# Attention Q and K projections moved to the wide hi/lo split product over two PSUM banks, with the partial sums joined on VectorE

A Trainium2 kernel in raw Bass, reviewed for correctness before it was run.

## The reference

~~~python
import jax
import jax.numpy as jnp
from jax import lax
import numpy as np
D_MODEL = 1024
BATCH = 1
SEQ = 256
DEPTH = 1
ATTN_HEADS = 8
ATTN_HEAD_DIM = 64
ATTN_WIDTH = ATTN_HEADS * ATTN_HEAD_DIM
MOBA_BLOCK = 256
MOBA_TOP_K = 3
Q_BLOCK = 128
MLSTM_HEADS = 4
MLSTM_HEAD_DIM = 128
MLSTM_WIDTH = MLSTM_HEADS * MLSTM_HEAD_DIM
MLSTM_CHUNK = 128
CONV_WIDTH = 4
FFN_HIDDEN = -(-8 * D_MODEL // (3 * 256)) * 256
NORM_EPS = 1e-6
IN_SPLITS = (ATTN_WIDTH, ATTN_WIDTH, ATTN_WIDTH,
             MLSTM_WIDTH, MLSTM_WIDTH, MLSTM_WIDTH, MLSTM_WIDTH,
             MLSTM_HEADS, MLSTM_HEADS, D_MODEL, D_MODEL)
IN_WIDTH = sum(IN_SPLITS)
kernel_name = 'hybrid_moba_mlstm_swiglu'
def rms_norm(x, g):
    xf = x.astype(jnp.float32)
    y = xf * lax.rsqrt(jnp.mean(xf * xf, axis=-1, keepdims=True) + NORM_EPS)
    return (y * g.astype(jnp.float32)).astype(x.dtype)
def to_heads(t, n_heads):
    b, s, w = t.shape
    return t.reshape(b, s, n_heads, w // n_heads).transpose(0, 2, 1, 3)
def from_heads(t):
    b, h, s, d = t.shape
    return t.transpose(0, 2, 1, 3).reshape(b, s, h * d)
def causal_depthwise_conv(x, w):
    width = w.shape[0]
    s = x.shape[1]
    xp = jnp.pad(x, ((0, 0), (width - 1, 0), (0, 0)))
    y = xp[:, 0:s] * w[0]
    for j in range(1, width):
        y = y + xp[:, j:j + s] * w[j]
    return y
def moba_attention(q, k, v, slopes):
    b, h, s, d = q.shape
    n_blk = -(-s // MOBA_BLOCK)
    s_pad = n_blk * MOBA_BLOCK
    pad = ((0, 0), (0, 0), (0, s_pad - s), (0, 0))
    k_pad = jnp.pad(k, pad)
    v_pad = jnp.pad(v, pad)
    k_blk = k_pad.reshape(b, h, n_blk, MOBA_BLOCK, d)
    v_blk = v_pad.reshape(b, h, n_blk, MOBA_BLOCK, d)
    k_mean = jnp.mean(k_blk.astype(jnp.float32), axis=3)
    top_k = min(MOBA_TOP_K, n_blk)
    n_sel = top_k * MOBA_BLOCK
    n_q = s // Q_BLOCK
    q_chunks = jnp.moveaxis(q.reshape(b, h, n_q, Q_BLOCK, d), 2, 0)
    b_ix = jnp.arange(b)[:, None, None, None]
    h_ix = jnp.arange(h)[None, :, None, None]
    blk_ids = jnp.arange(n_blk)
    key_off = jnp.arange(MOBA_BLOCK)
    scale = d ** -0.5
    slope = slopes[None, :, None, None]
    def one_block(args):
        q_i, q_blk = args
        t = q_blk * Q_BLOCK + jnp.arange(Q_BLOCK)
        own = (q_blk * Q_BLOCK) // MOBA_BLOCK
        qf = q_i.astype(jnp.float32)
        gate = jnp.einsum('bhqd,bhnd->bhqn', qf, k_mean)
        gate = jnp.where(blk_ids < own, gate, -jnp.inf)
        _, idx = lax.top_k(gate, top_k)
        k_sel = k_blk[b_ix, h_ix, idx].reshape(b, h, Q_BLOCK, n_sel, d)
        v_sel = v_blk[b_ix, h_ix, idx].reshape(b, h, Q_BLOCK, n_sel, d)
        pos_sel = (idx[..., None] * MOBA_BLOCK + key_off).reshape(b, h, Q_BLOCK, n_sel)
        valid_sel = jnp.repeat(jnp.arange(top_k) < own, MOBA_BLOCK)
        s_sel = jnp.einsum('bhqd,bhqkd->bhqk', qf, k_sel.astype(jnp.float32)) * scale
        s_sel = s_sel - slope * (t[:, None] - pos_sel)
        s_sel = jnp.where(valid_sel, s_sel, -jnp.inf)
        k_own = lax.dynamic_slice_in_dim(k_pad, own * MOBA_BLOCK, MOBA_BLOCK, axis=2)
        v_own = lax.dynamic_slice_in_dim(v_pad, own * MOBA_BLOCK, MOBA_BLOCK, axis=2)
        pos_own = own * MOBA_BLOCK + key_off
        s_own = jnp.einsum('bhqd,bhkd->bhqk', qf, k_own.astype(jnp.float32)) * scale
        s_own = s_own - slope * (t[:, None] - pos_own[None, :])
        s_own = jnp.where(pos_own[None, :] <= t[:, None], s_own, -jnp.inf)
        p = jax.nn.softmax(jnp.concatenate([s_sel, s_own], axis=-1), axis=-1)
        o = (jnp.einsum('bhqk,bhqkd->bhqd', p[..., :n_sel], v_sel.astype(jnp.float32))
             + jnp.einsum('bhqk,bhkd->bhqd', p[..., n_sel:], v_own.astype(jnp.float32)))
        return o.astype(q.dtype)
    out = lax.map(one_block, (q_chunks, jnp.arange(n_q)))
    return jnp.moveaxis(out, 0, 2).reshape(b, h, s, d)
def mlstm_chunkwise(q, k, v, log_i, log_f):
    b, h, s, d = q.shape
    L = MLSTM_CHUNK
    nc = s // L
    def chunks(t):
        return jnp.moveaxis(t.reshape((b, h, nc, L) + t.shape[3:]), 2, 0)
    qf = q.astype(jnp.float32)
    kf = k.astype(jnp.float32) * (d ** -0.5)
    vf = v.astype(jnp.float32)
    bcum = jnp.moveaxis(jnp.cumsum(log_f.reshape(b, h, nc, L), axis=-1), 2, 0)
    causal = jnp.tril(jnp.ones((L, L), dtype=bool))
    def step(carry, xs):
        C, n, m = carry
        qc, kc, vc, ic, bc = xs
        dmat = bc[..., :, None] - bc[..., None, :] + ic[..., None, :]
        dmat = jnp.where(causal, dmat, -jnp.inf)
        inter = bc + m[..., None]
        m_t = jnp.maximum(inter, jnp.max(dmat, axis=-1))
        w_intra = jnp.exp(dmat - m_t[..., None])
        w_inter = jnp.exp(inter - m_t)
        sc = jnp.einsum('bhtd,bhsd->bhts', qc, kc) * w_intra
        num = (w_inter[..., None] * jnp.einsum('bhtd,bhde->bhte', qc, C)
               + jnp.einsum('bhts,bhse->bhte', sc, vc))
        den = w_inter * jnp.einsum('bhtd,bhd->bht', qc, n) + jnp.sum(sc, axis=-1)
        h_out = num / jnp.maximum(jnp.abs(den), jnp.exp(-m_t))[..., None]
        b_last = bc[..., -1]
        g = b_last[..., None] - bc + ic
        m_new = jnp.maximum(b_last + m, jnp.max(g, axis=-1))
        w_s = jnp.exp(g - m_new[..., None])
        decay = jnp.exp(b_last + m - m_new)
        C = decay[..., None, None] * C + jnp.einsum('bhs,bhsd,bhse->bhde', w_s, kc, vc)
        n = decay[..., None] * n + jnp.einsum('bhs,bhsd->bhd', w_s, kc)
        return (C, n, m_new), h_out
    init = (jnp.zeros((b, h, d, d), jnp.float32),
            jnp.zeros((b, h, d), jnp.float32),
            jnp.zeros((b, h), jnp.float32))
    _, hs = lax.scan(step, init, (chunks(qf), chunks(kf), chunks(vf), chunks(log_i), bcum))
    return jnp.moveaxis(hs, 0, 2).reshape(b, h, s, d)
def head_layer_norm(h, g):
    mu = jnp.mean(h, axis=-1, keepdims=True)
    var = jnp.mean(jnp.square(h - mu), axis=-1, keepdims=True)
    nh, dh = h.shape[1], h.shape[3]
    return (h - mu) * lax.rsqrt(var + NORM_EPS) * g.astype(jnp.float32).reshape(nh, dh)[None, :, None, :]
def setup_inputs(seed: int = 0) -> dict:
    key = jax.random.key(seed)
    ks = jax.random.split(key, 16)
    f32 = jnp.float32
    nrm = lambda k, shp: jax.random.normal(k, shp, f32)
    return {
        'x': nrm(ks[0], (BATCH, SEQ, D_MODEL)),
        'mix_norm_g': 1.0 + 0.02 * nrm(ks[1], (DEPTH, D_MODEL)),
        'w_in': nrm(ks[2], (DEPTH, D_MODEL, IN_WIDTH)) * D_MODEL ** -0.5,
        'conv_qk': nrm(ks[3], (DEPTH, CONV_WIDTH, 2 * MLSTM_WIDTH)) * CONV_WIDTH ** -0.5,
        'b_igate': 0.1 * nrm(ks[4], (DEPTH, MLSTM_HEADS)),
        'b_fgate': jnp.linspace(3.0, 6.0, MLSTM_HEADS, dtype=f32)[None, :] + 0.1 * nrm(ks[5], (DEPTH, MLSTM_HEADS)),
        'mlstm_norm_g': 1.0 + 0.02 * nrm(ks[6], (DEPTH, MLSTM_WIDTH)),
        'w_out_attn': nrm(ks[7], (DEPTH, ATTN_WIDTH, D_MODEL)) * ATTN_WIDTH ** -0.5,
        'w_out_mlstm': nrm(ks[8], (DEPTH, MLSTM_WIDTH, D_MODEL)) * MLSTM_WIDTH ** -0.5,
        'w_o': nrm(ks[9], (DEPTH, D_MODEL, D_MODEL)) * D_MODEL ** -0.5,
        'ffn_norm_g': 1.0 + 0.02 * nrm(ks[10], (DEPTH, D_MODEL)),
        'w_ffn_gate': nrm(ks[11], (DEPTH, D_MODEL, FFN_HIDDEN)) * D_MODEL ** -0.5,
        'w_ffn_up': nrm(ks[12], (DEPTH, D_MODEL, FFN_HIDDEN)) * D_MODEL ** -0.5,
        'w_ffn_down': nrm(ks[13], (DEPTH, FFN_HIDDEN, D_MODEL)) * FFN_HIDDEN ** -0.5,
        'final_norm_g': 1.0 + 0.02 * nrm(ks[14], (D_MODEL,)),
    }
def reference(x, mix_norm_g, w_in, conv_qk, b_igate, b_fgate, mlstm_norm_g,
              w_out_attn, w_out_mlstm, w_o, ffn_norm_g, w_ffn_gate, w_ffn_up,
              w_ffn_down, final_norm_g):
    f32 = jnp.float32
    slopes = jnp.exp2(-8.0 * jnp.arange(1, ATTN_HEADS + 1, dtype=f32) / ATTN_HEADS)
    split_points = np.cumsum(IN_SPLITS)[:-1].tolist()
    for layer in range(DEPTH):
        h = rms_norm(x, mix_norm_g[layer])
        proj = h @ w_in[layer]
        (q_a, k_a, v_a, q_m, k_m, v_m, o_m, i_m, f_m, g_a, g_m) = jnp.split(proj, split_points, axis=-1)
        y_a = from_heads(moba_attention(to_heads(q_a, ATTN_HEADS), to_heads(k_a, ATTN_HEADS),
                                        to_heads(v_a, ATTN_HEADS), slopes))
        qk_m = jax.nn.silu(causal_depthwise_conv(jnp.concatenate([q_m, k_m], axis=-1), conv_qk[layer]))
        q_m, k_m = jnp.split(qk_m, 2, axis=-1)
        log_i = (i_m.astype(f32) + b_igate[layer].astype(f32)).transpose(0, 2, 1)
        log_f = jax.nn.log_sigmoid(f_m.astype(f32) + b_fgate[layer].astype(f32)).transpose(0, 2, 1)
        h_m = mlstm_chunkwise(to_heads(q_m, MLSTM_HEADS), to_heads(k_m, MLSTM_HEADS),
                              to_heads(v_m, MLSTM_HEADS), log_i, log_f)
        h_m = h_m * jax.nn.sigmoid(to_heads(o_m, MLSTM_HEADS).astype(f32))
        y_m = from_heads(head_layer_norm(h_m, mlstm_norm_g[layer])).astype(x.dtype)
        merged = (jax.nn.sigmoid(g_a) * (y_a @ w_out_attn[layer])
                  + jax.nn.sigmoid(g_m) * (y_m @ w_out_mlstm[layer]))
        x = x + merged @ w_o[layer]
        h = rms_norm(x, ffn_norm_g[layer])
        x = x + (jax.nn.silu(h @ w_ffn_gate[layer]) * (h @ w_ffn_up[layer])) @ w_ffn_down[layer]
    return rms_norm(x, final_norm_g)
_drawn_inputs = setup_inputs
def setup_inputs(seed=0):
    import zlib
    import numpy as np
    out = dict(_drawn_inputs(seed))
    spreads = {}
    factors = {'mix_norm_g': 2.738,
     'b_igate': 64.0,
     'mlstm_norm_g': 5.43,
     'ffn_norm_g': 4.402,
     'final_norm_g': 8.265}
    for name, (base, spread) in spreads.items():
        noise = np.random.default_rng([zlib.crc32(name.encode()), seed]).standard_normal(out[name].shape)
        drawn = base * np.exp(spread * noise) if base else spread * noise
        out[name] = jnp.asarray(drawn.astype(out[name].dtype))
    for name, factor in factors.items():
        out[name] = (out[name] * factor).astype(out[name].dtype)
    return out
~~~

## The kernel before

This version passed the check below.

Parts that the change does not touch are left out, as marked.

~~~python
from contextlib import ExitStack
import concourse.bass as bass
from concourse import mybir
ALU = mybir.AluOpType
ACT = mybir.ActivationFunctionType
F32 = mybir.dt.float32
F32R = mybir.dt.float32r
BF16 = mybir.dt.bfloat16
P = 128
S = 256
T = S // P
D = 1024
KT = D // P
H_A, D_A = 8, 64
H_M, D_M = 4, 128
W_A, W_M = H_A * D_A, H_M * D_M
CONV = 4
F = 2816
EPS = 1e-6
MASKED = -1e30
LOWEST = -3.0e38
Q_A, K_A, V_A = 0, W_A, 2 * W_A
Q_M = 3 * W_A
K_M, V_M, O_M = Q_M + W_M, Q_M + 2 * W_M, Q_M + 3 * W_M
I_M = Q_M + 4 * W_M
G_A = I_M + 2 * H_M
G_M = G_A + D
CH = 2048
RAW = 3
RING = 6
BLOCKS = [Q_M, K_M, Q_A, K_A, V_A, V_M, O_M, G_A, G_A + 512, G_M, G_M + 512]
FEATURE_MAJOR = 4
GATES = 7
NB = len(BLOCKS)
C_OUT = 2 * NB
C_WO = C_OUT + 4
C_FFN = C_WO + 4
FG = F // 256
FIRST = 0
HALVES = (slice(0, D // 2), slice(D // 2, D))
WARM = 32
AHEAD = 4
def slot_of(c):
    return c % RING
def build(nc, x, mix_norm_g, w_in, conv_qk, b_igate, b_fgate, mlstm_norm_g, w_out_attn,
# ... lines 46 to 55 left out
    with ExitStack() as ctx:
        def sb(name, shape, dt=F32):
            return ctx.enter_context(nc.sbuf_tensor(name, shape, dt))
        def sem(name):
            return ctx.enter_context(nc.semaphore(name))
# ... lines 61 to 120 left out
        pp = ctx.enter_context(nc.psum_tensor("pp", [P, 4, 512], F32))
        pa = ctx.enter_context(nc.psum_tensor("pa", [P, 4, 512], F32))
# ... lines 123 to 132 left out
        lo_ready = sem("lo_ready")
        chunk_used = sem("chunk_used")
        ones_set = sem("ones_set")
        pool_step = sem("pool_step")
# ... lines 137 to 139 left out
        sel_r_set = sem("sel_r_set")
        mrow_hi_set = sem("mrow_hi_set")
        mrow_lo_set = sem("mrow_lo_set")
        alibi_set = sem("alibi_set")
        sumsq_done = sem("sumsq_done")
        rstd_done = sem("rstd_done")
        normed = sem("normed")
        squares_warm = sem("squares_warm")
        first_half_loaded = sem("first_half_loaded")
        first_half_hi = sem("first_half_hi")
        first_half_lo = sem("first_half_lo")
        vec_turned = sem("vec_turned")
        vcol_set = sem("vcol_set")
        turned = sem("turned")
        hT_hi_set = sem("hT_hi_set")
        hT_lo_set = sem("hT_lo_set")
        wif_hi_set = sem("wif_hi_set")
        wif_lo_set = sem("wif_lo_set")
        wif_padded = sem("wif_padded")
        tile0_done = sem("tile0_done")
        proj_free = [sem(f"proj_free{s}") for s in range(2)]
        tap3_done = sem("tap3_done")
        conv_step = sem("conv_step")
        silu_done = sem("silu_done")
        gates_done = sem("gates_done")
        gate_rows_set = sem("gate_rows_set")
        log_done = sem("log_done")
        exp1_done = sem("exp1_done")
        scans_done = sem("scans_done")
        exp_m_done = sem("exp_m_done")
        cols_turned = sem("cols_turned")
        m_spread = sem("m_spread")
        rcol_set = sem("rcol_set")
        w_exp_done = sem("w_exp_done")
        w_masked = sem("w_masked")
        qk_m_done = sem("qk_m_done")
        w_ready = sem("w_ready")
        v_ml_set = sem("v_ml_set")
        scores_done = sem("scores_done")
        scores_read = sem("scores_read")
        nsmax_set = sem("nsmax_set")
        exp_done = sem("exp_done")
        prob_ready = sem("prob_ready")
        prob_turned = sem("prob_turned")
        pT_set = sem("pT_set")
        pv_done = sem("pv_done")
        ya_hi_set = sem("ya_hi_set")
        ya_lo_set = sem("ya_lo_set")
        num_done = sem("num_done")
# ... lines 189 to 284 left out
        def _(pool):
# ... lines 286 to 332 left out
            for lo in (0, 256):
                part = wm[:, :, lo:lo + 128]
                nc.gpsimd.affine_select(out=part, in_=part, compare_op=ALU.is_ge, fill=0.0, base=0,
                                        pattern=[[0, H_M], [1, 128]], channel_multiplier=-1
                                        ).then_inc(w_masked, 1)
            pool.wait_ge(var_set, H_M)
            link(nc.gpsimd.tensor_scalar(lnv[:, :], mv[:, :, 1], EPS, None, ALU.add))
            nc.gpsimd.tensor_tensor(lnr[:, :], lnv[:, :], minus_half[:, :], ALU.pow).then_inc(lnr_set, 1)
            for n in range(2, 6):
                rsqrt(n)
        @block.scalar
        def _(act):
            def split_hi(c):
                act.wait_ge(chunk_loaded[c % RAW], 16 * (c // RAW + 1))
                if c >= RING:
                    act.wait_ge(chunk_used, c - RING + 1)
                nc.scalar.activation(w_hi[:, slot_of(c), :], w_raw[:, c % RAW, :], ACT.Copy).then_inc(hi_ready, 1)
            def square(n, h, wait, value):
                act.wait_ge(wait, value)
                if n:
                    act.wait_ge(sumsq_done, 2 * n + h - 1)
                half = slice(512 * h, 512 * (h + 1))
                nc.scalar.activation(o_sb[:, half], x_t[:, n % 2, half], ACT.Square, scale=D ** -0.5,
                                     accum_out=sumsq[:, 2 * n + h:2 * n + h + 1]).then_inc(sumsq_done, 1)
            def turn_hi(e, t, banks, which=(0, 1)):
                for b in which:
                    act.wait_ge(turned, 2 * e + b + 1)
                    nc.scalar.activation(hT_hi[:, 4 * b:4 * b + 4, t * P:(t + 1) * P],
                                         banks[b].rearrange("p (k n) -> p k n", k=4), ACT.Copy).then_inc(hT_hi_set, 1)
            def tap3(c):
                b, h = divmod(c, 2)
                act.wait_ge(chunk_used, c + 1)
                if c == 0:
                    act.wait_ge(vcol_set, 1)
                for f in range(2):
                    ft = 4 * b + 2 * h + f
                    col = 4 + 3 * 8 + ft
                    ins = nc.scalar.activation(qk_m[:, ft, :], pp[:, 2 * (b % 2) + h, f * S:(f + 1) * S],
                                               ACT.Copy, scale=vcol[:, col:col + 1])
                ins.then_inc(tap3_done, 1)
            def copy_qk(c):
                b, h = divmod(c, 2)
                act.wait_ge(chunk_used, c + 1)
                ft = 4 * (b - 2) + 2 * h
                nc.scalar.activation(qk_a[:, ft:ft + 2, :],
                                     pp[:, 2 * (b % 2) + h, :].rearrange("p (f n) -> p f n", f=2),
                                     ACT.Copy).then_inc(proj_free[b % 2], 1)
            def read_gate(c):
                b, h = divmod(c, 2)
                act.wait_ge(chunk_used, c + 1)
                n = 2 * ((b - GATES) % 2) + h
                nc.scalar.activation((region_a, region_b)[(b - GATES) // 2][:, 512 * n:512 * (n + 1)],
                                     pp[:, 2 * (b % 2) + h, :], ACT.Sigmoid).then_inc(proj_free[b % 2], 1)
            def merged_hi(j):
                act.wait_ge(merged, j + 1)
                nc.scalar.activation(hT_hi[:, 2 * j:2 * j + 2, :], qk_m[:, 2 * j:2 * j + 2, :], ACT.Copy
                                     ).then_inc(m_hi_set, 1)
            def read_block(b, dst, func):
                for t in range(T):
                    if t == 0:
                        act.wait_ge(tile0_done, b - FEATURE_MAJOR + 1)
                    else:
                        act.wait_ge(chunk_used, 2 * b + 2)
                    nc.scalar.activation(dst(t), pp[:, 2 * (b % 2) + t, :], func).then_inc(proj_free[b % 2], 1)
            def softmax_exp(p):
                act.wait_ge(nsmax_set, p + 1)
                for e in range(2):
                    for lo, hi, q in ((0, 128, 0), (128, 384, 1)):
                        n = 4 * p + 2 * e + q
                        part = prob[:, p % 2, e, lo:hi]
                        ins = nc.scalar.activation(part, part, ACT.Exp, bias=nsmax[:, n:n + 1],
                                                   scale=D_A ** -0.5, accum_out=ssum[:, n:n + 1])
                ins.then_inc(exp_done, 1)
            def copy_pT(p):
                act.wait_ge(prob_turned, p + 1)
                if p:
                    act.wait_ge(pv_done, p)
                else:
                    act.wait_ge(m_spread, 1)
                for e in range(2):
                    ins = nc.scalar.activation(pT[:, e, :], pa[:, 2 + e, 0:384], ACT.Copy)
                ins.then_inc(pT_set, 1)
            def ya_hi(p):
                act.wait_ge(pv_done, p + 1)
                nc.scalar.activation(yT_hi[:, p, :], pa[:, 0, 0:S], ACT.Copy).then_inc(ya_hi_set, 1)
            act.wait_ge(squares_warm, 1)
            nc.scalar.activation(sinv[:, 0:8], minus_half[:, :], ACT.Square)
# ... lines 420 to 423 left out
            act.wait_ge(first_half_loaded, 16)
            nc.scalar.activation(w_hi[:, 0, 0:CH // 2], w_raw[:, 0, 0:CH // 2], ACT.Copy).then_inc(first_half_hi, 1)
            turn_hi(0, 0, (pa[:, 0, :], pa[:, 1, :]), (1,))
            turn_hi(1, 1, (pp[:, 2, :], pp[:, 3, :]))
            act.wait_ge(chunk_loaded[0], 16)
            nc.scalar.activation(w_hi[:, 0, CH // 2:CH], w_raw[:, 0, CH // 2:CH], ACT.Copy).then_inc(hi_ready, 1)
            for c in range(1, AHEAD):
                split_hi(c)
                if c == 2:
                    act.wait_ge(wif_padded, 2)
                    nc.scalar.activation(wif[:, :, 0:36], wif_pad, ACT.Copy).then_inc(wif_hi_set, 1)
                    nc.scalar.activation(wif[:, :, 36:64], wif_pad[:, :, 4:32], ACT.Copy).then_inc(wif_hi_set, 1)
            for c in range(C_OUT):
                if c == 1:
                    act.wait_ge(sel_set, 1)
                    nc.scalar.activation(sel_r, sel, ACT.Copy).then_inc(sel_r_set, 1)
                    nc.scalar.activation(m_rows, sel[:, 0:S], ACT.Copy, scale=0.0).then_inc(sel_r_set, 1)
                if c == 2:
                    act.wait_ge(gate_rows_set, 1)
# ... lines 443 to 445 left out
                if c == 3:
                    act.wait_ge(scans_done, 1)
                    nc.scalar.activation(m_rows[0:H_M, :], row_m, ACT.Copy).then_inc(mrow_hi_set, 1)
                    nc.scalar.activation(row_e, row_e, ACT.Exp, scale=-1.0).then_inc(exp_m_done, 1)
                if c in (4, 5):
                    for n in ((0, 1, 2), (3,))[c - 4]:
                        act.wait_ge(conv_step, 6 * (n + 1))
                        nc.scalar.activation(qk_m[:, 2 * n:2 * n + 2, :], qk_m[:, 2 * n:2 * n + 2, :],
                                             ACT.Silu).then_inc(silu_done, 1)
# ... lines 455 to 521 left out
            split_hi(C_FFN + 5)
            act.wait_ge(chunk_used, C_FFN + 2)
            nc.scalar.activation(hid[:, 0, :].rearrange("p (t n) -> p t n", t=T), pa[:, 2:4, 0:256], ACT.Silu
                                 ).then_inc(silu_f_done, 1)
# ... lines 526 to 530 left out
            def hidden(i, g):
                def two(ap):
                    return ap[:, g % 2, :].rearrange("p (f n) -> p f n", f=2)
                act.wait_ge(chunk_used, i * 6 + (C_FFN + 3 * g))
                if i is not FIRST:
                    act.wait_ge(a_lo_set, i * 2 + (g - 1))
                nc.scalar.activation(two(hid), pa[:, 0:2, S:2 * S], ACT.Copy).then_inc(gate_rest, 1)
                act.wait_ge(chunk_used, i * 6 + (C_FFN + 3 * g + 1))
                nc.scalar.activation(two(up_sum), pa[:, 2:4, S:2 * S], ACT.Copy).then_inc(up_rest, 1)
                act.wait_ge(gate_summed, i * 2 + g)
                nc.scalar.activation(hid[:, g % 2, :], hid[:, g % 2, :], ACT.Silu).then_inc(silu_f_done, 1)
                act.wait_ge(prod_done, i * 2 + g + 1)
                if i is not FIRST:
                    act.wait_ge(chunk_used, i * 6 + (C_FFN + 3 * g - 1))
                nc.scalar.activation(yT_hi[:, 2 * (g % 2):2 * (g % 2) + 2, :],
                                     hid[:, g % 2, :].rearrange("p (f n) -> p f n", f=2), ACT.Copy
                                     ).then_inc(a_hi_set, 1)
            hidden(FIRST, 1)
            with act.Fori(1, (FG - 1) // 2) as i:
                for j in range(2):
                    c = C_FFN + 2 + 3 * j
                    for r in range(3):
                        act.wait_ge(chunk_loaded[(c + r) % RAW], i * 32 + 16 * ((c + r) // RAW + 1))
                        act.wait_ge(chunk_used, i * 6 + (c + r - RING + 1))
                        nc.scalar.activation(w_hi[:, slot_of(c + r), :], w_raw[:, (c + r) % RAW, :], ACT.Copy
                                             ).then_inc(hi_ready, 1)
# ... lines 557 to 563 left out
            act.wait_ge(rstd_done, 5)
            nc.scalar.activation(rb_t[:, 0, HALVES[0]], rb_t[:, 0, HALVES[0]], ACT.Copy, scale=rstd[:, 4:5]
                                 ).then_inc(out00_ready, 1)
            square(5, 1, x3_ready, 4)
            act.wait_ge(gained, 2)
            act.wait_ge(rstd_done, 6)
            nc.scalar.activation(rb_t[:, 1, HALVES[1]], rb_t[:, 1, HALVES[1]], ACT.Copy, scale=rstd[:, 5:6]
                                 ).then_inc(out11_ready, 1)
            act.wait_ge(out11_ready, 1)
            act.dma_start(out_d[:, 1, HALVES[1]], rb_t[:, 1, HALVES[1]]).then_inc(stored, 16)
        @block.vector
        def _(dve):
# ... lines 576 to 580 left out
            def split_lo(c):
                dve.wait_ge(hi_ready, c + 1)
                nc.vector.tensor_tensor(w_lo[:, slot_of(c), :], w_raw[:, c % RAW, :],
                                        w_hi[:, slot_of(c), :].bitcast(F32), ALU.subtract).then_inc(lo_ready, 1)
            def turn_lo(e, t, banks):
                for b, bank in enumerate(banks):
                    dve.wait_ge(hT_hi_set, 2 * e + b + 1)
                    part = (slice(None), slice(4 * b, 4 * b + 4), slice(t * P, (t + 1) * P))
                    nc.vector.tensor_tensor(hT_lo[part], bank.rearrange("p (k n) -> p k n", k=4),
                                            hT_hi[part].bitcast(F32), ALU.subtract).then_inc(hT_lo_set, 1)
            def conv(c):
                b, h = divmod(c, 2)
                dve.wait_ge(tap3_done, c + 1)
                for s in range(1, CONV):
                    for f in range(2):
                        ft = 4 * b + 2 * h + f
                        col = 4 + (CONV - 1 - s) * 8 + ft
                        n = 6 * c + 2 * (s - 1) + f
                        if s > 1:
                            dve.wait_ge(conv_step, n - 1)
                        ins = nc.vector.scalar_tensor_tensor(
                            out=qk_m[:, ft, s:S], in0=pp[:, 2 * (b % 2) + h, f * S:(f + 1) * S - s],
                            scalar=vcol[:, col:col + 1], in1=qk_m[:, ft, s:S], op0=ALU.mult, op1=ALU.add)
                        ins.then_inc(conv_step, 1)
            def score_w(h):
                dve.wait_ge(qk_m_done, h + 1)
                if h == 0:
                    dve.wait_ge(w_masked, 2)
                nc.vector.scalar_tensor_tensor(out=wm[:, h, :], in0=pa[:, h % 2, 0:384], scalar=D_M ** -0.5,
                                               in1=wm[:, h, :], op0=ALU.mult, op1=ALU.mult).then_inc(w_ready, 1)
            def score_max(p):
                dve.wait_ge(alibi_set, 2)
                if p >= 2:
                    dve.wait_ge(prob_turned, p - 1)
                for e in range(2):
                    dve.wait_ge(scores_done, 2 * p + e + 1)
                    for lo, hi, q in ((0, 128, 0), (128, 384, 1)):
                        n = 4 * p + 2 * e + q
                        ins = nc.vector.tensor_tensor_reduce(
                            out=prob[:, p % 2, e, lo:hi], in0=pa[:, 2 + e, lo:hi],
                            in1=alibi[:, 2 * p + e, lo:hi], scale=1.0, scalar=LOWEST, op0=ALU.add,
                            op1=ALU.max, accum_out=smax[:, n:n + 1])
                    ins.then_inc(scores_read, 1)
                dve.wait_ge(scores_read, 2 * p + 2)
                nc.vector.tensor_scalar(nsmax[:, 4 * p:4 * p + 4], smax[:, 4 * p:4 * p + 4], -D_A ** -0.5, None,
                                        ALU.mult).then_inc(nsmax_set, 1)
            def prob_scale(p):
                dve.wait_ge(exp_done, p + 1)
                link(nc.vector.reciprocal(sinv[:, 4 * p:4 * p + 4], ssum[:, 4 * p:4 * p + 4]))
                for e in range(2):
                    for lo, hi, q in ((0, 128, 0), (128, 384, 1)):
                        n = 4 * p + 2 * e + q
                        part = prob[:, p % 2, e, lo:hi]
                        ins = nc.vector.tensor_scalar(part, part, sinv[:, n:n + 1], None, ALU.mult)
                ins.then_inc(prob_ready, 1)
            def ya_lo(p):
# ... lines 637 to 639 left out
            def head_out(h):
                dve.wait_ge(num_done, h + 1)
                if h == 0:
                    dve.wait_ge(proj_free[0], 6)
                both = pa[:, 1, 0:2 * (D_M + 1)].rearrange("p (t n) -> p t n", t=T)
                link(nc.vector.scalar_tensor_tensor(
# ... lines 646 to 663 left out
            def merge_attention(n):
                if n == 0:
                    dve.wait_ge(proj_free[0], 10)
                    dve.wait_ge(proj_free[1], 8)
                dve.wait_ge(chunk_used, C_OUT + 2 * n + 1)
                part = region_a[:, 1024 * n:1024 * (n + 1)]
                nc.vector.tensor_tensor(part, (pa, pp)[n][:, 0:2, :].rearrange("p b n -> p (b n)"), part, ALU.mult)
            def merge_mlstm(n):
                dve.wait_ge(chunk_used, C_OUT + 2 * n + 2)
                for b in range(2):
                    part = slice(512 * (2 * n + b), 512 * (2 * n + b + 1))
# ... lines 675 to 683 left out
            def residual(t, n, bank, done, value, ready):
                half = slice(512 * n, 512 * (n + 1))
                dve.wait_ge(done, value)
                nc.vector.tensor_tensor(x_t[:, t, half], bank, x_t[:, t, half], ALU.add).then_inc(ready, 1)
            def norm(n, gain):
                t = n % 2
# ... lines 690 to 714 left out
                    nc.vector.tensor_copy(wif_pad[:, :, 0:4], wif_raw[:, :, 0:4]).then_inc(wif_padded, 1)
                    nc.vector.tensor_copy(wif_pad[:, :, 32:36], wif_raw[:, :, 4:8]).then_inc(wif_padded, 1)
            for c in range(C_OUT):
                if c == 2:
                    dve.wait_ge(gates_done, 1)
                    dve.wait_ge(bif_loaded, 32)
                    nc.vector.tensor_scalar(row_i, pa[0:H_M, 0, 0:S], b_if[:, 0:1], None, ALU.add)
                    link(nc.vector.tensor_scalar(row_f, pa[32:32 + H_M, 0, 0:S], b_if[:, 1:2], None, ALU.add))
                    nc.vector.tensor_tensor(row_i, pa[64:64 + H_M, 0, 0:S], row_i, ALU.add)
                    link(nc.vector.tensor_tensor(row_f, pa[96:96 + H_M, 0, 0:S], row_f, ALU.add))
                    nc.vector.scalar_tensor_tensor(out=row_l, in0=row_f, scalar=-1.0, in1=row_f, op0=ALU.mult,
                                                   op1=ALU.min).then_inc(gate_rows_set, 1)
                    dve.wait_ge(log_done, 1)
                    dve.wait_ge(ones_set, 1)
                    link(nc.vector.scalar_tensor_tensor(out=row_f, in0=row_f, scalar=0.0, in1=row_l,
                                                        op0=ALU.min, op1=ALU.subtract))
                    link(nc.vector.tensor_tensor_scan(row_b, row_one, row_f, 0.0, ALU.mult, ALU.add))
                    link(nc.vector.tensor_tensor(row_i, row_i, row_b, ALU.subtract))
                    link(nc.vector.tensor_tensor_scan(row_m, row_one, row_i, 0.0, ALU.mult, ALU.max))
                    nc.vector.tensor_tensor(row_e, row_b, row_m, ALU.add).then_inc(scans_done, 1)
                    dve.wait_ge(mrow_hi_set, 1)
                    dve.wait_ge(sel_r_set, 2)
                    nc.vector.tensor_tensor(m_rows[32:32 + H_M, :], row_m, m_rows[0:H_M, :].bitcast(F32),
                                            ALU.subtract).then_inc(mrow_lo_set, 1)
                if c == 4:
                    dve.wait_ge(cols_turned, 1)
                    nc.vector.tensor_copy(rcol[:, :], pa[:, 1, 0:16]).then_inc(rcol_set, 1)
                if c in (6, 8):
                    score_w(c - 6)
                    score_w(c - 5)
                if c == 10:
                    score_max(0)
                if c == 11:
                    prob_scale(0)
                    score_max(1)
                if c == 12:
                    prob_scale(1)
                    dve.wait_ge(cols_turned, 1)
                    dve.wait_ge(m_spread, 1)
                    nc.vector.memset(vm[:, :, :, D_M:D_M + 1], 1.0).then_inc(v_ml_set, 1)
                    for t in range(T):
                        if t == 0:
                            dve.wait_ge(tile0_done, 2)
                        else:
                            dve.wait_ge(chunk_used, 2 * 5 + 2)
                        nc.vector.tensor_copy(vm[:, t, :, 0:D_M],
                                              pp[:, 2 + t, :].rearrange("p (h n) -> p h n", h=H_M)
                                              ).then_inc(proj_free[1], 1)
                if c == 13:
                    ya_lo(0)
# ... lines 765 to 769 left out
                    score_max(3)
                if c == 16:
                    prob_scale(3)
                    head_out(0)
                if c == 17:
                    ya_lo(2)
                    head_out(1)
                if c == 18:
                    ya_lo(3)
                    head_out(2)
                if c == 19:
                    head_out(3)
                    dve.wait_ge(lnr_set, 1)
                    dve.wait_ge(var_set, H_M)
                    for h in range(H_M):
                        for t in range(T):
                            part = o_t[:, t, h * D_M:(h + 1) * D_M]
                            n = 2 * h + t
                            ins = nc.vector.tensor_scalar(part, part, mv[:, n, 0:1], lnr[:, n:n + 1],
                                                          ALU.subtract, ALU.mult)
                    ins.then_inc(y_normed, 1)
                split_lo(c + AHEAD)
                if c < 4:
                    conv(c)
                if c == 21:
                    for b in range(2):
                        dve.wait_ge(ym_hi_set, b + 1)
                        for f in range(2):
                            h = 2 * b + f
                            ins = nc.vector.scalar_tensor_tensor(
                                out=yT_lo[:, 4 + h, :], in0=pa[:, 2 + b, f * S:(f + 1) * S],
                                scalar=vcol[:, h:h + 1], in1=yT_hi[:, 4 + h, :].bitcast(F32),
                                op0=ALU.mult, op1=ALU.subtract)
                        ins.then_inc(ym_lo_set, 1)
            split_lo(C_WO)
            split_lo(C_WO + 1)
            merge_attention(0)
            split_lo(C_WO + 2)
            merge_mlstm(0)
            merged_lo(0)
            merged_lo(1)
            split_lo(C_WO + 3)
            merge_attention(1)
            split_lo(C_FFN)
            merge_mlstm(1)
            merged_lo(2)
            merged_lo(3)
            dve.wait_ge(x_reloaded, 16)
            dve.wait_ge(gain_ffn_loaded, 16)
# ... lines 819 to 823 left out
            turn_lo(2, 0, (pa[:, 0, :], pa[:, 1, :]))
            residual(1, 0, pp[:, 2, :], chunk_used, C_WO + 3, x2_ready)
            residual(1, 1, pp[:, 3, :], chunk_used, C_WO + 4, x2_ready)
            norm(3, gain_ffn)
            turn_lo(3, 1, (pp[:, 0, :], pp[:, 1, :]))
# ... lines 829 to 831 left out
            dve.wait_ge(silu_f_done, 1)
            dve.wait_ge(chunk_used, C_FFN + 2)
            first = hid[:, 0, :].rearrange("p (t n) -> p t n", t=T)
            nc.vector.tensor_tensor(first, pa[:, 2:4, 256:512], first, ALU.mult).then_inc(prod_done, 1)
# ... lines 836 to 840 left out
            def hidden(i, g):
                def two(ap):
                    return ap[:, g % 2, :].rearrange("p (f n) -> p f n", f=2)
                dve.wait_ge(gate_rest, i * 2 + g)
                nc.vector.tensor_tensor(two(hid), pa[:, 0:2, 0:S], two(hid), ALU.add).then_inc(gate_summed, 1)
                dve.wait_ge(up_rest, i * 2 + g)
                nc.vector.tensor_tensor(two(up_sum), pa[:, 2:4, 0:S], two(up_sum), ALU.add).then_inc(up_summed, 1)
                dve.wait_ge(silu_f_done, i * 2 + g + 1)
                dve.wait_ge(up_summed, i * 2 + g)
# ... lines 850 to 853 left out
                nc.vector.tensor_tensor(yT_lo[part], hid[:, g % 2, :].rearrange("p (f n) -> p f n", f=2),
                                        yT_hi[part].bitcast(F32), ALU.subtract).then_inc(a_lo_set, 1)
            hidden(FIRST, 1)
            with dve.Fori(1, (FG - 1) // 2) as i:
# ... lines 858 to 887 left out
        def _(pe):
            mm = nc.tensor.matmul
            def feature_chunk(c, bank):
                s = slot_of(c)
                hi, lo = w_hi[:, s, :], w_lo[:, s, :]
# ... lines 893 to 899 left out
                return ins
            def split_chunk(c, banks):
                s = slot_of(c)
                for f in range(2):
# ... lines 904 to 960 left out
            def scores(p):
                if p == 0:
                    pe.wait_ge(w_exp_done, 2 * H_M)
                    pe.wait_ge(proj_free[0], 2)
                    pe.wait_ge(proj_free[1], 2)
                if p == 1:
                    pe.wait_ge(scores_read, 2)
# ... lines 968 to 984 left out
            def pv(p):
# ... lines 986 to 988 left out
                else:
                    pe.wait_ge(w_ready, H_M)
                    pe.wait_ge(proj_free[0], 4)
                for e in range(2):
                    half = slice(e * D_A, (e + 1) * D_A)
# ... lines 994 to 997 left out
            def numerators(h):
                if h == 0:
                    pe.wait_ge(w_ready, H_M)
                    pe.wait_ge(v_ml_set, 1)
                    pe.wait_ge(proj_free[1], 4)
                else:
                    pe.wait_ge(num_read, h)
                n = D_M + 1
# ... lines 1006 to 1014 left out
                            h = 2 * b + f
                            ins = nc.tensor.transpose(pa[:, 2 + b, f * S + t * P:f * S + (t + 1) * P],
                                                      o_t[:, t, h * D_M:(h + 1) * D_M], ident[:, :])
                    ins.then_inc(ym_turned, 1)
            for c in range(C_OUT):
                b, h = divmod(c, 2)
                if c:
                    pe.wait_ge(lo_ready, c + 1)
                if c == 0:
                    hh, hl, lh = (w_hi, hT_hi), (w_hi, hT_lo), (w_lo, hT_hi)
                    order = ((hh, 0), (hl, 0), (hh, 1), (hl, 1), (lh, 1), (lh, 0))
                    for f in range(2):
                        for n, ((w_part, x_part), half) in enumerate(order):
                            pe.wait_ge(((first_half_hi, hi_ready) if w_part is w_hi else
                                        (first_half_lo, lo_ready))[half], 1)
                            pe.wait_ge(hT_hi_set if x_part is hT_hi else hT_lo_set, 3 + half)
                            for k in range(4 * half, 4 * half + 4):
                                ins = mm(pp[:, 0, f * S:(f + 1) * S],
                                         w_part[:, 0, k * 256 + f * P:k * 256 + (f + 1) * P], x_part[:, k, :],
                                         start=(n == 0 and k == 0), stop=(n == 5 and k == 3))
                    ins.then_inc(chunk_used, 1)
                elif b < FEATURE_MAJOR or b >= GATES:
                    if b >= GATES:
                        pe.wait_ge(proj_free[b % 2], 2 * (b // 2 - 1) - 1 + h)
                    elif b >= 2:
                        pe.wait_ge(conv_step, 6 * (c - 3))
                    if c == 1:
                        pe.wait_ge(vcol_set, 1)
                    feature_chunk(c, pp[:, 2 * (b % 2) + h, :]).then_inc(chunk_used, 1)
                else:
                    for t in range(T):
                        if h == 0:
                            pe.wait_ge(proj_free[b % 2], 2 * (b // 2 - 1) - 1 + t)
                        for k in range(4):
                            ins = token_product(pp[:, 2 * (b % 2) + t, :], hT_hi, hT_lo, 4 * h + k, t,
                                                slice(512 * k, 512 * (k + 1)), slot_of(c),
                                                h == 0 and k == 0, h == 1 and k == 3)
                        if h == 1 and t == 0:
                            ins.then_inc(tile0_done, 1)
                    ins.then_inc(chunk_used, 1)
                if c == 1:
                    gates()
                elif c == 5:
                    gate_columns()
                elif c in (6, 8):
                    mlstm_scores(c - 6)
                    mlstm_scores(c - 5)
                elif c in (9, 10):
                    scores(c - 9)
                elif c == 11:
                    prob_turn(0)
                elif c == 12:
                    pv(0)
                    scores(2)
                elif c == 13:
                    prob_turn(1)
                elif c == 14:
                    pv(1)
                    scores(3)
                elif c == 15:
                    prob_turn(2)
                    numerators(0)
                elif c == 16:
                    pv(2)
                    prob_turn(3)
                    numerators(1)
                elif c == 17:
                    pv(3)
                    numerators(2)
                elif c == 18:
                    numerators(3)
                elif c == 20:
                    ym_turn()
            for n in range(2):
                banks = (pa, pp)[n]
                for m in range(2):
# ... lines 1091 to 1095 left out
                    elif m == 0:
                        pe.wait_ge(proj_free[0], 10)
                    else:
                        pe.wait_ge(proj_free[1], 8)
                    c = C_OUT + 2 * n + m
                    s = slot_of(c)
                    pe.wait_ge(lo_ready, c + 1)
                    for f in range(4):
                        o = banks[:, 2 * m + f // 2, (f % 2) * S:(f % 2 + 1) * S]
                        for k in range(4):
# ... lines 1106 to 1108 left out
                            ins = mm(o, w_lo[:, s, w], yT_hi[:, 4 * m + k, :], start=False, stop=(k == 3))
                    ins.then_inc(chunk_used, 1)
            for t in range(T):
                for h in range(2):
# ... lines 1113 to 1116 left out
                    for n in range(2):
# ... lines 1118 to 1123 left out
                        if t == 1:
                            ins.then_inc(chunk_used, 1)
                        elif h == 1:
                            ins.then_inc(wo_half, 1)
            for t in range(T):
# ... lines 1129 to 1140 left out
                if t == 1:
                    ins.then_inc(chunk_used, 2)
            def down(a, s, t, k, start, stop):
                for n in range(2):
# ... lines 1145 to 1147 left out
            def group(i, g):
                start = i is FIRST and g == 1
                c = C_FFN + 3 * g - 1
                for r in range(2):
# ... lines 1152 to 1154 left out
                    elif r == 1:
                        pe.wait_ge(prod_done, 1)
                    split_chunk(c + r, pa[:, 2 * r:2 * r + 2, :]).then_inc(chunk_used, 1)
                    if start and r == 0:
                        pe.wait_ge(prod_done, 1)
# ... lines 1160 to 1167 left out
                for t in range(T):
                    for k in range(2):
                        ins = down((g - 1) % 2, slot_of(c + 2), t, k, start and k == 0, False)
                ins.then_inc(chunk_used, 1)
            group(FIRST, 1)
            group(FIRST, 2)
# ... lines 1174 to 1186 left out
_INS = ['x', 'mix_norm_g', 'w_in', 'conv_qk', 'b_igate', 'b_fgate', 'mlstm_norm_g', 'w_out_attn',
        'w_out_mlstm', 'w_o', 'ffn_norm_g', 'w_ffn_gate', 'w_ffn_up', 'w_ffn_down', 'final_norm_g']
def kernel(**inputs):
# ... lines 1190 to 1194 left out
    for name in _INS:
        a = np.ascontiguousarray(inputs[name])
        arrays[f"in_{name}"] = a
        args.append(nc.dram_tensor(f"in_{name}", a.shape, mybir.dt.from_np(a.dtype), kind="ExternalInput").ap())
    args.append(nc.dram_tensor("out_x", (1, S, D), F32, kind="ExternalOutput").ap())
# ... lines 1200 to 1202 left out
~~~

## The change

The four chunks that project the attention queries and keys (c = 4..7) now use `split_chunk`, the form the FFN already uses. One wide product fills two banks of `pp`, with the main part in columns 0:S and the rest in S:2S. ScalarE copies the rest into `qk_a`, and VectorE's new `sum_qk` adds the main part and releases the bank pair. The row-statistics copy moves one step later on VectorE so that it does not hold up the first sum.

~~~diff
--- before.py
+++ after.py
@@ -160,8 +160,9 @@
         proj_free = [sem(f"proj_free{s}") for s in range(2)]
         tap3_done = sem("tap3_done")
         conv_step = sem("conv_step")
         silu_done = sem("silu_done")
+        qk_rest = sem("qk_rest")
         gates_done = sem("gates_done")
         gate_rows_set = sem("gate_rows_set")
         log_done = sem("log_done")
         exp1_done = sem("exp1_done")
@@ -373,11 +374,10 @@
             def copy_qk(c):
                 b, h = divmod(c, 2)
                 act.wait_ge(chunk_used, c + 1)
                 ft = 4 * (b - 2) + 2 * h
-                nc.scalar.activation(qk_a[:, ft:ft + 2, :],
-                                     pp[:, 2 * (b % 2) + h, :].rearrange("p (f n) -> p f n", f=2),
-                                     ACT.Copy).then_inc(proj_free[b % 2], 1)
+                nc.scalar.activation(qk_a[:, ft:ft + 2, :], pp[:, 2 * h:2 * h + 2, S:2 * S], ACT.Copy
+                                     ).then_inc(qk_rest, 1)
             def read_gate(c):
                 b, h = divmod(c, 2)
                 act.wait_ge(chunk_used, c + 1)
                 n = 2 * ((b - GATES) % 2) + h
@@ -601,8 +601,14 @@
                         ins = nc.vector.scalar_tensor_tensor(
                             out=qk_m[:, ft, s:S], in0=pp[:, 2 * (b % 2) + h, f * S:(f + 1) * S - s],
                             scalar=vcol[:, col:col + 1], in1=qk_m[:, ft, s:S], op0=ALU.mult, op1=ALU.add)
                         ins.then_inc(conv_step, 1)
+            def sum_qk(c):
+                b, h = divmod(c, 2)
+                ft = 4 * (b - 2) + 2 * h
+                part = qk_a[:, ft:ft + 2, :]
+                dve.wait_ge(qk_rest, c - 3)
+                nc.vector.tensor_tensor(part, pp[:, 2 * h:2 * h + 2, 0:S], part, ALU.add).then_inc(proj_free[h], 1)
             def score_w(h):
                 dve.wait_ge(qk_m_done, h + 1)
                 if h == 0:
                     dve.wait_ge(w_masked, 2)
@@ -735,9 +741,9 @@
                     dve.wait_ge(mrow_hi_set, 1)
                     dve.wait_ge(sel_r_set, 2)
                     nc.vector.tensor_tensor(m_rows[32:32 + H_M, :], row_m, m_rows[0:H_M, :].bitcast(F32),
                                             ALU.subtract).then_inc(mrow_lo_set, 1)
-                if c == 4:
+                if c == 5:
                     dve.wait_ge(cols_turned, 1)
                     nc.vector.tensor_copy(rcol[:, :], pa[:, 1, 0:16]).then_inc(rcol_set, 1)
                 if c in (6, 8):
                     score_w(c - 6)
@@ -790,8 +796,10 @@
                     ins.then_inc(y_normed, 1)
                 split_lo(c + AHEAD)
                 if c < 4:
                     conv(c)
+                elif c < 8:
+                    sum_qk(c)
                 if c == 21:
                     for b in range(2):
                         dve.wait_ge(ym_hi_set, b + 1)
                         for f in range(2):
@@ -1035,13 +1043,18 @@
                     ins.then_inc(chunk_used, 1)
                 elif b < FEATURE_MAJOR or b >= GATES:
                     if b >= GATES:
                         pe.wait_ge(proj_free[b % 2], 2 * (b // 2 - 1) - 1 + h)
-                    elif b >= 2:
-                        pe.wait_ge(conv_step, 6 * (c - 3))
+                    elif b == 2:
+                        pe.wait_ge(conv_step, 12 * (h + 1))
+                    elif b == 3:
+                        pe.wait_ge(proj_free[h], 1)
                     if c == 1:
                         pe.wait_ge(vcol_set, 1)
-                    feature_chunk(c, pp[:, 2 * (b % 2) + h, :]).then_inc(chunk_used, 1)
+                    if b in (2, 3):
+                        split_chunk(c, pp[:, 2 * h:2 * h + 2, :]).then_inc(chunk_used, 1)
+                    else:
+                        feature_chunk(c, pp[:, 2 * (b % 2) + h, :]).then_inc(chunk_used, 1)
                 else:
                     for t in range(T):
                         if h == 0:
                             pe.wait_ge(proj_free[b % 2], 2 * (b // 2 - 1) - 1 + t)
~~~

## The check

The check is the build for the chip, then a run in the instruction-level simulator with its race detector on. The run must end, and the outputs must be finite and agree with the reference within bounds. The ways it can end:

A. it passes
B. a data race: two accesses to the same memory (SBUF, PSUM or DRAM) that nothing orders, a PSUM bank conflict among them
C. a semaphore race: a wait that different increments can meet, or an increment or clear that is not ordered with a wait and can change what the wait sees
D. deadlock or hang: instructions wait on each other for ever, whether the build finds the cycle, the simulator stops, or the run times out
E. NaN or inf turns up in an output or on the way
F. wrong values: finite, but they differ from the reference by more than the check allows
G. a read of memory that was never written or still holds another tile's data, or an access out of bounds
H. the build refuses the kernel: no space, an operand or instruction that the hardware rules do not allow, or a check of the builder such as low-precision accumulation
I. the chip stops the program with an error

## The review, before the run

**Bank map.** Before, c = 4, 5, 6, 7 used `pp` banks 0, 1, 2, 3, one each. Now `split_chunk(c, pp[:, 2 * h:2 * h + 2, :])` puts c = 4 and 6 in banks 0–1 and c = 5 and 7 in banks 2–3. Each pair is therefore filled twice before the V_A block.

**Entry to c = 4 and 5.** `pe.wait_ge(conv_step, 12 * (h + 1))` gives 12 and 24. `conv` adds 6 per chunk, so 12 covers banks 0 and 1 and 24 covers banks 2 and 3. The `tap3` reads come before `conv` through `tap3_done`. Safe.

**Entry to c = 6 and 7.** `pe.wait_ge(proj_free[h], 1)` is met by `sum_qk(4)` and `sum_qk(5)`. Each follows its `copy_qk` through `qk_rest >= c - 3`, that is 1 and 2. Both readers of the pair are done. Safe.

**Entry to c = 8 (b = 4, V_A).** This branch is unchanged: `pe.wait_ge(proj_free[b % 2], 2 * (b // 2 - 1) - 1 + t)`. For b = 4 it waits for 1 at t = 0 and 2 at t = 1.
- Formerly the increments of `proj_free[0]` were `copy_qk(4)` (bank 0) and `copy_qk(5)` (bank 1), so 1 meant that bank 0 was free.
- Now they are `sum_qk(4)` and `sum_qk(6)`. The value 1 only says that c = 4 has been consumed. Bank 0 then holds c = 6 until the value is 2.
- At t = 0 the matmuls write `pp[:, 0, :]`, all 512 columns, with the first as a start. `copy_qk(6)` reads bank 0 columns S:2S and `sum_qk(6)` reads columns 0:S.

**Can anything else order c = 8, t = 0 after `sum_qk(6)`?**
- On VectorE, `sum_qk(6)` follows `score_w(0)`, `score_w(1)` and `split_lo(10)` in iteration 6. `score_w(1)` waits for `qk_m_done` 2, so `sum_qk(6)` comes after `mlstm_scores(1)`, and no wait inside that function can cover it.
- After that, PE takes c = 7, with `lo_ready >= 8` and `proj_free[1] >= 1` (`sum_qk(5)`). Then it takes c = 8, with `lo_ready >= 9`, from `split_lo(8)` in VectorE iteration 4.
- All of these precede `sum_qk(6)`, and the t = 1 wait for 2 comes after the t = 0 matmuls.

PE's write to bank 0 is therefore unordered with VectorE's read. The visible waits do not order it with ScalarE's read either. The overlap is realistic, because `sum_qk(6)` queues behind a 2048-column split that needs chunk 10, while PE needs only chunk 8. By the Trainium skill's PSUM page, a TensorE write beside another engine's read in one bank and quadrant is also a collision.

**Entry to c = 10 (b = 5).** The same formula gives 1 for `proj_free[1]` and has the same weakness. However, `scores(0)`, issued after c = 9, waits for both semaphores to reach 2. That covers `sum_qk(7)`, so this one is safe by position.

**`qk_a` to the scores.** `scores(0)` waits for 2 and 2, which covers all four sums. Safe.

**Totals.** Each `proj_free` still gains 2 from these chunks, so the later thresholds 4, 6, 8 and 10 hold. The VectorE increments precede the later ScalarE ones through PE, so no semaphore race is seen.

**Deadlock.** `rcol` moves to iteration 5, before `sum_qk(5)` and after `sum_qk(4)`. That needs only `copy_qk(4)` and PE c = 4. `gate_columns` follows PE c = 5, which needs only `conv_step` 24. The W exponentials lie in lines left out; a cycle would need them waiting for `rcol_set` before `copy_qk(4)`, or waiting for later PE work. Unlikely.

**Shapes and rules.** Both operands are [128, 2, 256], as in the FFN `hidden`. `sum_qk` has one PSUM input and one SBUF input. The dtype of `qk_a` is not shown; a float32r tile without `bitcast(F32)` is a small build risk.

**Numerics.** The same three partial products are summed in another order.

**Least trust:** the t = 0 wait before c = 8, `proj_free[0] >= 1`, now one release short.

Chances: A 4%, B 86%, C 2%, D 3%, E 0.5%, F 2%, G 0.5%, H 1.5%, I 0.5%.

Forecast: B

## The result

The version failed with a data race.

~~~text
PsumBankConflict: PSUM bank conflict (core 0): PE WRITE(pp) and the earlier Activation READ(pp) both use PSUM bank 0, partitions 0-31, and nothing orders them: the earlier instruction is Activation instruction #52 and engine PE is only synchronized with Activation instructions through #50. Two engines may not access one 2048-byte PSUM bank within the same 32-partition quadrant at the same time, reads included and whether or not their bytes overlap (here partitions 0-127 on Activation and 0-127 on PE): the bank is one single-ported RAM per partition and the hardware does not arbitrate. On trn2 the NEFF runs to completion and NRT reports TRAINIUM_NC_ERROR_TYPE_PSUM_COLLISION (NRT_EXEC_COMPLETED_WITH_ERR, code 1004), a colliding read can return corrupted data and a colliding Activation or DVE write is mostly dropped; measured for every pairing of a PE write, an Activation read or write and a DVE read or write in one block, clean across quadrants and across banks. Order the two with a semaphore wait, or put them on different banks. (neuron-cc's scheduler fences such pairs, in a pass concourse does not run; Tile serializes the accesses to each PSUM bank.)
Prior Instruction I-383 : ACT Activation wait:S[chunk_used]>=7 out=[dt.float32@region_b_set+1024:[[2048, 128], [1, 512]]] in=[dt.float32@pp_set+256:[[2048, 128], [512, 2], [1, 256]], 0, 1, 0] func=ActivationFunctionType.Copy  update:S[qk_rest]++1
Current Instruction I-1640 :  PE Matmult wait:S[proj_free0]>=1 out=[dt.float32@pp_set:[[2048, 128], [1, 512]]] in=[dt.float32r@w_hi_set+4096:[[12288, 128], [1, 512]], dt.float32r@hT_set:[[4096, 128], [1, 128]]] start_tensor_calc=True stop_tensor_calc=False tile_size=(128, 128) tile_position=(0, 0) 
~~~

## The repair

A later version passed the same check. Against the failing version:

~~~diff
--- before.py
+++ after.py
@@ -1051,19 +1051,19 @@
                     if c == 1:
                         pe.wait_ge(vcol_set, 1)
                     if b in (2, 3):
                         split_chunk(c, pp[:, 2 * h:2 * h + 2, :]).then_inc(chunk_used, 1)
                     else:
                         feature_chunk(c, pp[:, 2 * (b % 2) + h, :]).then_inc(chunk_used, 1)
                 else:
                     for t in range(T):
                         if h == 0:
-                            pe.wait_ge(proj_free[b % 2], 2 * (b // 2 - 1) - 1 + t)
+                            pe.wait_ge(proj_free[b % 2], max(2 * (b // 2 - 1) - 1 + t, 2))
                         for k in range(4):
                             ins = token_product(pp[:, 2 * (b % 2) + t, :], hT_hi, hT_lo, 4 * h + k, t,
                                                 slice(512 * k, 512 * (k + 1)), slot_of(c),
                                                 h == 0 and k == 0, h == 1 and k == 3)
                         if h == 1 and t == 0:
                             ins.then_inc(tile0_done, 1)
                     ins.then_inc(chunk_used, 1)
                 if c == 1:
                     gates()
~~~

## Why

**What the message names.** The earlier instruction waits for `S[chunk_used]>=7`, updates `qk_rest`, reads `pp` from element 256 in two runs of 256 spaced 512 apart, and writes at offset 1024.
- `copy_qk(c)` waits for c + 1, so c = 6.
- For c = 6, b = 3, h = 0 and ft = 4, so the output starts at 4 × 256 = 1024. The input is `pp[:, 2 * h:2 * h + 2, S:2 * S]`, the right halves of banks 0 and 1.

The later instruction is a starting matmul into all 512 columns of bank 0, behind `S[proj_free0]>=1`, with weights at offset 4096 of `w_hi`. That is slot 2 of 2048 columns, and `slot_of(8)` = 8 % 6 = 2. It is c = 8 (b = 4), t = 0, k = 0.

**The fault.** The wait before that matmul is `pe.wait_ge(proj_free[b % 2], 2 * (b // 2 - 1) - 1 + t)`. For b = 4 it asks for 1 at t = 0 and 2 at t = 1. The change did not touch this line, but changed what the count means.
- Before, `copy_qk(4)` and `copy_qk(5)` made the first two increments of `proj_free[0]`. Chunk 4 lived in bank 0 and chunk 5 in bank 1, so a count of 1 meant that bank 0 was free.
- After, `sum_qk` ends in `.then_inc(proj_free[h], 1)`, so the two increments come from c = 4 and c = 6. Each of these chunks fills both bank 0 and bank 1. A count of 1 says only that chunk 4 has been read, and this same value lets chunk 6 into the pair through `pe.wait_ge(proj_free[h], 1)`.

At c = 8, t = 0 the value 1 has therefore already been seen by PE at c = 6. The wait adds no order after the readers of chunk 6. `copy_qk(6)` may still be reading bank 0, and `sum_qk(6)`, which waits for `qk_rest` 3, comes later still. The other visible waits of PE on the way lead to `sum_qk(5)` and `split_lo(8)`, not to these two readers. The message agrees: PE is synchronized with Activation only through #50, and the read is #52.

**The repair.** It changes one line: the value becomes `max(2 * (b // 2 - 1) - 1 + t, 2)`.
- For b = 4 both trips of t now wait for 2. The second increment is `sum_qk(6)`, which waits for `qk_rest >= c - 3` = 3. The third increment of `qk_rest` is `copy_qk(6)` if ScalarE issues the copies in chunk order, as its loop over `c` suggests; the calls themselves stand in lines left out. One wait thus orders PE after both readers of banks 0 and 1.
- For b = 5, t = 0 rises from 1 to 2. This was already covered, because `scores(0)` runs after c = 9 and waits for both semaphores to reach 2.
- For b = 6 the values are 3 and 4, so `max` changes nothing.

The repair adds the missing order and does not merely quiet the check. It introduces no visible cycle: `sum_qk(6)` needs `qk_m_done` 2 from the `mlstm_scores` calls after c = 6 and chunk 10's high part, and `split_hi(10)` waits for `chunk_used` 5. None of these needs c = 8. The repaired version passed.

**Not settled.** The message reports the ScalarE read. The VectorE read by `sum_qk(6)` is unordered by the same argument, but no message shows it. Nothing shown says whether the accesses overlapped in simulated time, or what the outputs of the failing version would have been.

## On a chip

It could do harm on the chip: the PSUM page of the Trainium skill says a TensorE write beside a ScalarE or VectorE read in one bank and quadrant is not arbitrated, raises `PSUM_COLLISION` and mostly gives the reader wrong data. By the code, a matmul that ran ahead would also overwrite the partial sums of chunk 6 in bank 0, which are attention keys, before they are added. Whether the engines really overlap there depends on timing that no run above measures.

## The review in hindsight

The review forecast B and named the place the tool reported. The deciding step was to ask, for an untouched wait, which instructions now supply its count: "The value 1 only says that c = 4 has been consumed. Bank 0 then holds c = 6 until the value is 2." It then looked for another path of order through `lo_ready`, `proj_free[1]` and `score_w`, and found none.

It put the VectorE read by `sum_qk(6)` first and the ScalarE read second, more cautiously. The tool reported the ScalarE read by `copy_qk(6)`. Both stand behind the same missing release, so the reasoning holds for either.

It also separated the harmless twin at c = 10 correctly, by the position of `scores(0)`. Its small build risk over the dtype of `qk_a` is closed by the message, which prints that output as `dt.float32`.

## What to carry to other kernels

When a change alters which banks a producer fills or who increments a release semaphore, recheck every later wait on that semaphore, including waits outside the change. An equal total is not enough: write down what each single value now frees, since a count of 1 that used to free one bank may now mean only the first of two uses of a pair. For PSUM, check that a matmul is ordered after every earlier access by another engine to the bank and quadrant it writes, even when the columns differ.
